# A change to a kernel

A Trainium2 kernel in Tile. Each change is traced through the code before it is run; then its result is given, and at the end why.

## The inputs

From the reference program:

~~~python
D_MODEL = 1024
BATCH = 1
SEQ = 512
DEPTH = 2
GRID_W = 64
CTX_LEN = 256
N_MIXERS = 3
Q_BLOCK = 128
ROPE_THETA = 10000.0
NORM_EPS = 1e-6
N_MOD = 6
MLA_HEADS = 8
MLA_Q_LORA = 512
MLA_KV_LORA = 256
MLA_NOPE = 128
MLA_ROPE = 64
MLA_V = 128
CONV_WIDTH = 3
CONV_DIM = D_MODEL
GQA_HEADS = 16
GQA_KV_HEADS = 8
GQA_HEAD_DIM = 128
MOE_GROUPS = 4
MOE_EXPERTS_PER_GROUP = 8
MOE_EXPERTS = MOE_GROUPS * MOE_EXPERTS_PER_GROUP
MOE_TOP_K = 2
MOE_FF = 512
MOE_BLOCK = 128
kernel_name = "hybrid_mla_conv_gqa_hier_moe_dit"
~~~

The reference program's inputs, by name, type and shape:

~~~text
x: float32 [1, 512, 1024]
c: float32 [1, 1024]
ctx: float32 [1, 256, 1024]
c_ctx: float32 [1024]
w_mod: float32 [2, 1024, 6144]
b_mod: float32 [2, 6144]
norm_mix_g: float32 [2, 1024]
norm_ffn_g: float32 [2, 1024]
mla_w_dq: float32 [1, 1024, 512]
mla_g_q: float32 [1, 512]
mla_w_uq: float32 [1, 512, 1536]
mla_w_dkv: float32 [1, 1024, 320]
mla_g_kv: float32 [1, 256]
mla_w_ukv: float32 [1, 256, 2048]
mla_w_o: float32 [1, 1024, 1024]
conv_w_in: float32 [1, 1024, 3072]
conv_w: float32 [1, 3, 1024]
conv_w_out: float32 [1, 1024, 1024]
gqa_w_qkv: float32 [0, 1024, 4096]
gqa_q_norm_g: float32 [0, 128]
gqa_k_norm_g: float32 [0, 128]
gqa_w_o: float32 [0, 2048, 1024]
moe_w_group: float32 [2, 1024, 4]
moe_b_group: float32 [2, 4]
moe_w_expert: float32 [2, 1024, 32]
moe_b_expert: float32 [2, 32]
moe_w_gate: float32 [2, 32, 1024, 512]
moe_w_up: float32 [2, 32, 1024, 512]
moe_w_down: float32 [2, 32, 512, 1024]
final_norm_g: float32 [1024]
~~~

## The kernel

This version passes the check below. Parts that the changes do not touch are left out, as marked.

~~~python
from contextlib import ExitStack
import numpy as np
import concourse.bass as bass
import concourse.tile as tile
from concourse import mybir
from concourse._compat import with_exitstack
F32 = mybir.dt.float32
F32R = mybir.dt.float32r
BF16 = mybir.dt.bfloat16
I32 = mybir.dt.int32
AF = mybir.ActivationFunctionType
ALU = mybir.AluOpType
AX = mybir.AxisListType.X
PSUM = bass.MemoryType.PSUM
P = 128
D = 1024
SEQ = 512
CTX = 256
NKEY = CTX + SEQ
DEPTH = 2
GRID_W = 64
HEADS = 8
ROPE = 64
NOPE = 128
QL = 512
KVL = 256
EXPERTS = 32
GROUPS = 4
PER = 8
# ... lines 30 to 33 left out
TILE = 2048
# ... lines 35 to 37 left out
C_PIDX = C_IOTA + SEQ
C_TIDX = C_PIDX + 1
C_I8 = C_TIDX + 4
C_KEEP = C_I8 + PER
C_TRI = C_KEEP
# ... lines 43 to 46 left out
C_SINQ = C_COSQ + SEQ
C_PERM = C_SINQ + SEQ
C_ALL = C_PERM + P
def _constants():
    pos = np.arange(SEQ)
# ... lines 52 to 57 left out
    k[:, C_IOTA:C_IOTA + SEQ] = np.arange(SEQ)
# ... lines 59 to 67 left out
    for r in range(P):
        a, lo, i = (r % ROPE) // 32, (r % 32) < half, r % half
        k[r, C_COSQ:C_COSQ + SEQ] = cos[a, :, i]
        k[r, C_SINQ:C_SINQ + SEQ] = -sin[a, :, i] if lo else sin[a, :, i]
        k[r + half if lo else r - half, C_PERM + r] = 1.0
    return k
@with_exitstack
def backbone(ctx: ExitStack, tc: tile.TileContext, A, out):
    nc = tc.nc
    sync, act, dve, pool, pe = nc.sync, nc.scalar, nc.vector, nc.gpsimd, nc.tensor
    keep = ctx.enter_context(tc.tile_pool(name="keep", bufs=1))
    xq = ctx.enter_context(tc.tile_pool(name="xq", bufs=2))
    oz = ctx.enter_context(tc.tile_pool(name="oz", bufs=4))
    ws = ctx.enter_context(tc.tile_pool(name="ws", bufs=6))
    def wblk(name, dt=F32):
        return ws.tile([P, TILE], dt, tag="w", name=name)
    def ozblk(name, dt=F32R):
        return oz.tile([P, TILE], dt, tag="oz", name=name)
    def xblk(name, dt=F32):
        return xq.tile([P, TILE], dt, tag="x", name=name)
    def split(hi, lo, src, lo_engine=dve):
        act.copy(hi, src)
        lo_engine.tensor_sub(lo, src, hi.bitcast(F32))
    def mm3(o, ah, al, bh, bl, first, last):
        pe.matmul(o, ah, bh, start=first, stop=False)
        pe.matmul(o, ah, bl, start=False, stop=False)
        pe.matmul(o, al, bh, start=False, stop=last)
    st_kv = ExitStack()
    kv = st_kv.enter_context(tc.tile_pool(name="kv", bufs=1))
    st_c = ExitStack()
    cp_ = st_c.enter_context(tc.tile_pool(name="start", bufs=1))
    craw = cp_.tile([P, 2, 8], F32, name="craw")
    act.dma_start(craw[:, 0, :], A["c"][0].rearrange("(p j) -> p j", p=P))
    act.dma_start(craw[:, 1, :], A["c_ctx"].rearrange("(p j) -> p j", p=P))
    cond = cp_.tile([P, 8, 32], F32, name="cond")
    dve.memset(cond, 0.0)
    for r in range(2):
        act.activation(cond[:, :, r], craw[:, r, :], AF.Silu)
    lat = keep.tile([P, 8], F32, name="lat")
    dve.tensor_copy(lat, cond[:, :, 0])
    bcol, gcol = {}, {}
    def load_columns(l, pool_, eng):
        bcol[l] = pool_.tile([P, 6, 8], F32, name=f"bcol{l}{pool_.name}")
        gcol[l] = pool_.tile([P, 2, 8], F32, name=f"gcol{l}{pool_.name}")
# ... lines 112 to 125 stand in the diff
    ones = keep.tile([P, P], F32, name="ones")
    dve.memset(ones, 1.0)
    nrm = keep.tile([P, 32], F32, name="nrm")
    cw = keep.tile([P, 3, 8], F32, name="cw")
    ones_b = keep.tile([P, P], BF16, name="ones_b")
    dve.memset(ones_b, 1.0)
    tri_b = keep.tile([P, P], BF16, name="tri_b")
    mcol = keep.tile([P, DEPTH, 6, 2, 8], F32, name="mcol")
    R = keep.tile([P, 4, EXPERTS, NTAB], BF16, name="R")
    posm = keep.tile([P, 4, EXPERTS], F32, name="posm")
    novi = keep.tile([1, EXPERTS], I32, name="novi")
    def mod_load(l, g, j):
        wt = wblk(f"wm{l}{g}{j}")
        sync.dma_start(wt, A["w_mod"][l].rearrange("(p j) f -> p j f", j=8)[:, j, g * TILE:(g + 1) * TILE])
        return wt.rearrange("k (v p h q) -> k v h p q", v=2, p=P, h=2)
    def mod_product(mps, mv, j, first, last):
        for i in range(4):
            pe.matmul(mps[32 * i:32 * i + 32, :], cond[:, j, :], mv[:, i // 2, i % 2],
                      start=first, stop=last, tile_position=(0, 32 * i))
    def mod_finish(psum, macc, l, g):
        nr = 2 if (l, g) == (0, 0) else 1
        tps = psum.tile([P, 4, P], F32, tag="s1", name=f"mtp{l}{g}")
        for q in range(4):
            pe.transpose(tps[:, q, :], macc[:, :, q], ident)
        tv = tps.rearrange("p q (v h s) -> p v h q s", v=2, h=2)
        for r in range(nr):
            dve.tensor_add(
                mcol[:, l, 2 * g:2 * g + 2, r, :].rearrange("p v (h q) -> p v h q", h=2),
# ... lines 154 to 157 left out
    def mod_gain(l, v, nr):
        if v in (1, 4):
            for r in range(nr):
                c = mcol[:, l, v, r, :]
                dve.scalar_tensor_tensor(c, c, 1.0, gcol[l][:, 0 if v == 1 else 1, :], op0=ALU.add, op1=ALU.mult)
    def mod_steps(psum, wacc, l, v, h, blk, by_pool):
        mv = {}
        def load(n):
            mv[n] = blk(f"wm{l}{v}{h}{n}").rearrange("p (j f) -> p j f", j=4)
            sync.dma_start(mv[n], A["w_mod"][l].rearrange("(p j) f -> p j f", j=8)[
                :, 4 * n:4 * n + 4, v * D + h * 512:v * D + (h + 1) * 512])
        def step(j):
            w, c = mv[j // 4][:, j % 4], lat[:, j:j + 1]
            if j == 0:
                act.activation(wacc, w, AF.Identity, scale=c)
            elif by_pool:
                if j % 2:
                    dve.tensor_scalar_mul(w, w, c)
                else:
                    act.activation(w, w, AF.Identity, scale=c)
                pool.tensor_add(wacc, wacc, w)
            else:
                dve.scalar_tensor_tensor(wacc, w, c, wacc, op0=ALU.mult, op1=ALU.add)
        def finish():
            ps = psum.tile([P, 8], F32, tag="s1", name=f"mps{l}{v}{h}")
            wv = wacc.rearrange("k (p j) -> k p j", j=8)
            hs = slice(64 * h, 64 * h + 64)
            for j in range(8):
                pe.matmul(ps[hs, j:j + 1], wv[:, :, j], ones[:, :1], start=True, stop=True, tile_position=(0, 64 * h))
            dve.tensor_add(mcol[hs, l, v, 0, :], ps[hs], bcol[l][hs, v, :])
# ... lines 188 to 190 left out
    def diag_rows(diag, col):
        dve.tensor_mul(diag.rearrange("k (p j) -> k p j", j=8),
                       ident.unsqueeze(2).to_broadcast([P, P, 8]),
                       col.unsqueeze(1).to_broadcast([P, P, 8]))
    def rstd_of(sp, ss, n, dim, name, within=None):
        if within is None:
            v, s, r, t = (sp.tile([P, n], F32, tag=f"r{k}{n}", bufs=4 if k == "r" else 2, name=name + k) for k in "vsrt")
        else:
            v, s, r, t = (within[:, k * n:(k + 1) * n] for k in range(4))
        dve.tensor_scalar(v, ss, 1.0 / dim, EPS, op0=ALU.mult, op1=ALU.add)
        act.activation(s, v, AF.Sqrt)
        dve.reciprocal(r, s)
        dve.tensor_mul(t, r, r)
        dve.tensor_mul(t, t, v)
        dve.tensor_scalar(t, t, -0.5, 1.5, op0=ALU.mult, op1=ALU.add)
        dve.tensor_mul(r, r, t)
        return r
    def sq_sum(dst, src, width, junk):
        act.activation(junk[:, :width], src, AF.Square, accum_out=dst)
    def norms(srcs, junk):
        r = []
        def start():
            act.activation(nrm[:, 31:], ones[:, :1], AF.Sqrt)
        def root(i):
            n, at = (3, 1)[i], 15 * i
            v = rstd_of(None, nrm[:, at:at + n], n, D, "", nrm[:, at + n:])
            r.extend(v[:, k:k + 1] for k in range(n))
        def step(i):
            at = 15 * (i // 3) + i % 3
            sq_sum(nrm[:, at:at + 1], srcs[i], D, junk(i))
# ... lines 221 to 223 left out
    def transposed(tp, src):
        v = src.rearrange("t (p j) -> t j p", j=8)
        for j in range(8):
            pe.transpose(tp[:, j, :], v[:, j, :], ident)
    gates = {(l, e, i): None for l in range(DEPTH) for e in range(EXPERTS) for i in range(4)}
    downs = {}
    def load_gates(l, n, blk):
        e, h, w = n // 4, n % 4 // 2, ("moe_w_gate", "moe_w_up")[n % 2]
        if e < EXPERTS:
            b = blk(f"gu{l}_{n}", F32).rearrange("p (j f) -> p j f", j=4)
            sync.dma_start(b, A[w][l, e].rearrange("(p j) f -> p j f", j=8)[:, 4 * h:4 * h + 4, :])
            gates[l, e, n % 4] = b
    def load_down(l, e):
        if e < EXPERTS:
            downs[l, e] = []
            for h in range(2):
                b = wblk(f"d{l}_{e}_{h}").rearrange("p (q f) -> p q f", q=2)
                sync.dma_start(b, A["moe_w_down"][l, e][256 * h:256 * h + 256].rearrange("(q p) f -> p q f", q=2))
                downs[l, e].append(b)
    def wo_half(w, nm, dh, rawblk, blk):
        wv = w.rearrange("(k p) f -> p k f", p=P)
        raws, hi, lo, steps = [], [], [], []
        def load():
            for kh in range(2):
                raw = rawblk(f"wo{nm}{dh}{kh}")
                sync.dma_start(raw.rearrange("p (k f) -> p k f", k=4),
                               wv[:, 4 * kh:4 * kh + 4, dh * 512:(dh + 1) * 512])
                raws.append(raw)
        def make(kh, k):
            if k == 0:
                hi.append(blk(f"woh{nm}{dh}{kh}", F32R))
                lo.append(blk(f"wol{nm}{dh}{kh}", F32R))
            s = slice(k * 512, (k + 1) * 512)
# ... lines 257 to 261 left out
    def out_projection(psum, sp, l, hi, lo, halves, x, big, within, per_tile):
# ... lines 263 to 265 left out
        gps = psum.tile([P, D], F32, tag="s2", name=f"g1ps{l}")
# ... lines 267 to 271 left out
        for dh in range(2):
            wh, wl = halves[dh]
            for t in range(4):
                ps = psum.tile([P, 512], F32, tag="s1", name=f"op{l}{dh}{t}")
# ... lines 276 to 284 left out
                xs = x[t][:, dh * 512:(dh + 1) * 512]
                dve.tensor_add(xs, xs, tmp)
                per_tile(dh, t)
    def router_parts(psum, sp, l, x, big):
        NL = GROUPS + EXPERTS
# ... lines 290 to 292 left out
        bias = sp.tile([P, NL], F32, tag="bge", name=f"bge{l}")
# ... lines 294 to 303 left out
        def norm(t):
# ... lines 305 to 307 left out
            xn = hold["xn"][:, t % 2]
            ss = sp.tile([P, 1], F32, tag="ss1", bufs=4, name=f"fs{l}{t}")
# ... lines 310 to 323 left out
        def turn(t):
            tp = hold[t] = psum.tile([P, 8, P], F32, tag="s2", name=f"ftp{l}{t}")
            transposed(tp, hold["xn"][:, t % 2])
        def turned(t):
            tp, fT = hold[t], hold["fT"][:, t % 2]
# ... lines 329 to 334 left out
        def logits(t):
            fT = hold["fT"][:, t % 2]
            ps = psum.tile([P, P], F32, tag="s1", name=f"lgp{l}{t}")
# ... lines 338 to 341 left out
            pt = psum.tile([P, NL], F32, tag="s1", name=f"lgt{l}{t}")
            pe.transpose(pt, lT[:NL], ident[:NL, :NL])
            act.copy(lg[:, t, :], pt)
        def route():
# ... lines 346 to 367 left out
            gq, gh, gk = new(4, GROUPS), new(4, GROUPS), new(4)
# ... lines 369 to 411 left out
            pp = psum.tile([P, 4, EXPERTS], F32, tag="s1", name=f"pp{l}")
# ... lines 413 to 415 left out
            cp = psum.tile([1, EXPERTS], F32, tag="s1", name=f"cp{l}")
# ... lines 417 to 454 left out
    def moe(l, x, big, part, weights, start, step):
        with ExitStack() as st:
            psum = st.enter_context(tc.tile_pool(name=f"mps{l}", bufs=1, space=PSUM))
# ... lines 458 to 489 left out
            def fetch(pt, dst, js, tag, evac=True, bank="xt"):
# ... lines 491 to 496 left out
                def out_():
                    for j in js:
                        act.activation(dst[:, j, :], xt[:, j - js[0], :], AF.Identity,
                                       bias=mcol[:, l, 3, 0, j:j + 1], scale=mcol[:, l, 4, 0, j:j + 1])
# ... lines 501 to 515 left out
            def h_T(n, tag):
                c = FF * n // P
                tp = psum.tile([P, 256], F32, tag="ht", name=f"htp{l}_{tag}")[:, :c]
# ... lines 519 to 540 left out
            def combine(ns, tag):
                for n in ns:
# ... lines 543 to 545 left out
                    xs = x[t][:, 512 * h:512 * h + 512]
                    dve.tensor_add(xs, xs, cps)
            def block(e, pos, first, tag):
                pt = onehot(pos, first, 1, tag)
                xr = psum.tile([P, 512], F32, tag="xt", name=f"xr{l}_{tag}")
# ... lines 551 to 560 left out
                for j in range(4):
                    for h in range(2):
                        k = 4 * h + j
                        act.activation(xTo[:, k, :], tx[:, j, h], AF.Identity,
                                       bias=mcol[:, l, 3, 0, k:k + 1], scale=mcol[:, l, 4, 0, k:k + 1])
                slo, hTo = ys[:, :256], ys[:, 256:]
                for q in range(2):
                    c = slice(q * P, (q + 1) * P)
                    gu = psum.tile([P, 2, P], F32, tag="o" if q == 0 else "c", bufs=1 if q == 0 else 3, name=f"gu{l}_{tag}{q}")
# ... lines 570 to 580 left out
                for q in range(2):
                    c = slice(q * P, (q + 1) * P)
                    tp = psum.tile([P, P], F32, tag="xt", name=f"htp{l}_{tag}{q}")
                    pe.transpose(tp, slo[:, c], ident)
                    act.copy(hTo[:, c], tp)
# ... lines 586 to 591 left out
                cs = [slice(q * 256, (q + 1) * 256) for q in range(2)]
                for c in cs:
                    dve.scalar_tensor_tensor(ys[:, c], y[:, c], tab[:, EXPERTS, 1:2], g2[:, c], op0=ALU.mult, op1=ALU.mult)
                    act.copy(y0[:64, c], ys[:64, c])
                    act.copy(y1[64:, c], ys[64:, c])
# ... lines 597 to 599 left out
                for q, c in enumerate(cs):
                    for t in range(4):
                        cps = psum.tile([P, 2, 256], F32, tag="c", bufs=3, name=f"c{l}_{tag}_{t}{q}")
                        for h in range(2):
                            pe.matmul(cps[:, h], ohs[:, t * P:(t + 1) * P], yst[:, h, c], start=True, stop=True)
                        xs = x[t].rearrange("k (h f) -> k h f", h=2)[:, :, c]
                        dve.tensor_add(xs, xs, cps)
# ... lines 607 to 618 left out
            def tables(b):
                es = slice(b * NB, (b + 1) * NB)
# ... lines 621 to 632 left out
            diag_rows(diag, mcol[:, l, 5, 0, :])
            for n in (8, 9, 10):
                load_gates(l, n, wgt)
            def first(n):
                rest(n)
                rest1(n)
                gps = psum.tile([P, 512], F32, tag="c", bufs=3, name=f"g2ps{l}n{n}")
                for h in range(2):
                    pe.matmul(gps[64 * h:64 * h + 64, :], ones[:, :64], diag[:, h * 512:(h + 1) * 512],
                              start=True, stop=True, tile_position=(0, 64 * h))
                act.copy(g2, gps)
# ... lines 644 to 665 left out
            for e in range(EXPERTS):
                b = e // NB
                nv = nc.values_load(novi[0:1, e:e + 1], min_val=0, max_val=SEQ // SLOTS)
# ... lines 669 to 687 left out
    QW = NOPE + ROPE
    KW = KVL + ROPE
    scale = float(QW ** -0.5)
    st_ps = ExitStack()
    psum_ = st_ps.enter_context(tc.tile_pool(name="ps0", bufs=1, space=PSUM))
    class _PS:
        def __init__(self, p, n2, n1):
            self.p, self.n = p, {"s2": n2, "s1": n1}
        def tile(self, shape, dt, tag, name):
            return self.p.tile(shape, dt, tag=tag, name=name, bufs=self.n[tag])
    ps0 = _PS(psum_, 2, 4)
    ckT = [kv.tile([P, 2, NKEY], F32R, name=f"ckT{i}") for i in range(2)]
# ... lines 700 to 827 stand in the diff
                    dve.tensor_copy(kpe[:, t, c, :], o[:, KVL:])
            else:
                v = o[:, KVL:].rearrange("t (a h i) -> t a h i", a=2, h=2)
                at = (t - 2) * 32
                ct = ks[:, C_COST - C_KEEP + at:C_COST - C_KEEP + at + 32].rearrange("t (a i) -> t a i", a=2)
                sn = ks[:, C_SINT - C_KEEP + at:C_SINT - C_KEEP + at + 32].rearrange("t (a i) -> t a i", a=2)
                tm = sp.tile([P, 4, 2, 16], F32, tag="ktm", bufs=2, name=f"ktm{t}")
                dve.tensor_mul(tm[:, 0], v[:, :, 0, :], ct)
                dve.tensor_mul(tm[:, 1], v[:, :, 1, :], sn)
                dve.tensor_mul(tm[:, 2], v[:, :, 0, :], sn)
                dve.tensor_mul(tm[:, 3], v[:, :, 1, :], ct)
                for c in range(2):
                    kv_ = kpe[:, t, c, :].rearrange("t (a h i) -> t a h i", a=2, h=2)
# ... lines 841 to 872 stand in the diff
    with tc.tile_pool(name="att", bufs=1) as sp:
        cosq = kq[:, C_COSQ - C_START:C_COSQ - C_START + SEQ]
        sinq = kq[:, C_SINQ - C_START:C_SINQ - C_START + SEQ]
        permr = sp.tile([P, P], F32R, name="permr")
# ... lines 877 to 907 stand in the diff
            ps = ps0.tile([P, SEQ], F32, tag="s1", name=f"q{h}")
            for j in range(4):
                mm3(ps, uH[:, j, h % 2, :], uL[:, j, h % 2, :], cqT[0][:, j, :], cqT[1][:, j, :], j == 0, j == 3)
            qn[h] = sp.tile([P, 2, SEQ], F32R, tag="qn", bufs=2, name=f"qn{h}")
            split(qn[h][:, 0], qn[h][:, 1], ps)
        def q_rope(hp):
            uH, uL = uq[hp]
            ps = ps0.tile([P, SEQ], F32, tag="s1", name=f"qrp{hp}")
            for j in range(4):
                mm3(ps, uH[:, j, 2, :], uL[:, j, 2, :],
                    cqT[0][:, j, :], cqT[1][:, j, :], j == 0, j == 3)
            rr = sp.tile([P, 2, SEQ], F32R, tag="rr", name=f"rr{hp}")
            split(rr[:, 0], rr[:, 1], ps)
            rot = sp.tile([P, 2, SEQ], F32, tag="rot", name=f"rot{hp}")
            dve.tensor_mul(rot[:, 0], ps, cosq)
            return rr, rot
        def q_swap(hp, rr, rot):
            sw = ps0.tile([P, SEQ], F32, tag="s1", name=f"sw{hp}")
# ... lines 926 to 930 left out
            q = sp.tile([P, 3, SEQ], F32R, tag="qr", bufs=2, name=f"qr{hp}")
            act.copy(q[:64, 0], rt[:64])
            act.copy(q[64:, 1], rt[64:])
            act.copy(q[64:, 0], rt[:64])
            act.copy(q[:64, 1], rt[64:])
# ... lines 936 to 938 left out
        def values(hp, n):
            kvS = ukv[hp]
            if n == 0:
                for h in range(2):
                    vS[2 * hp + h] = sp.tile([P, 2, 6, P], F32R, tag="v", bufs=3, name=f"v{hp}{h}")
            ps = ps0.tile([P, 2, 2, P], F32, tag="s1", name=f"v{hp}_{n}")
            for i in range(2):
                tt = slice((2 * n + i) * P, (2 * n + i + 1) * P)
                for j in range(2):
                    mm3(ps[:, i], ckT[0][:, j, tt], ckT[1][:, j, tt], kvS[:, 0, j, :, 1, :], kvS[:, 1, j, :, 1, :], j == 0, j == 1)
            for h in range(2):
                v = vS[2 * hp + h]
                split(v[:, 0, 2 * n:2 * n + 2], v[:, 1, 2 * n:2 * n + 2], ps[:, :, h])
        def keys(h):
            kvS = ukv[h // 2]
            kT[h] = sp.tile([P, 2, NKEY], F32R, tag="kT", bufs=2, name=f"kT{h}")
            for lo_, hi_ in ((0, 512), (512, NKEY)):
                kps = ps0.tile([P, 512], F32, tag="s1", name=f"k{h}{lo_}")[:, :hi_ - lo_]
                for j in range(2):
                    mm3(kps, kvS[:, 0, j, h % 2, 0, :], kvS[:, 1, j, h % 2, 0, :],
                        ckT[0][:, j, lo_:hi_], ckT[1][:, j, lo_:hi_], j == 0, j == 1)
                split(kT[h][:, 0, lo_:hi_], kT[h][:, 1, lo_:hi_], kps)
        cols = (slice(0, 512), slice(512, NKEY))
        prob, pT = {}, {}
        def scores(u):
            h, qt = u // 4, u % 4
            qs = slice(qt * P, (qt + 1) * P)
            hs = slice(64 * (h % 2), 64 * (h % 2) + 64)
            kr = kB if h % 2 else kA
            k, q, r = kT[h], qn[h], qr[h // 2]
            s = ps0.tile([P, D], F32, tag="s2", name=f"s{u}")
            ops = ((q[:, 0, qs], lambda c: k[:, 0, c]), (q[:, 0, qs], lambda c: k[:, 1, c]),
                   (q[:, 1, qs], lambda c: k[:, 0, c]), (r[:, h % 2, qs], lambda c: kr[:, c]),
                   (r[hs, 2, qs], lambda c: kr[hs, c]))
            for n, (lt, rt) in enumerate(ops):
                for c in cols:
                    pe.matmul(s[:, c], lt, rt(c), start=n == 0, stop=n == 4)
            return s
# ... lines 977 to 988 stand in the diff
            sm = prob[u][1]
            dve.reciprocal(sm, sm)
            d = diags[u % 2]
            dve.tensor_scalar_mul(d, ident, sm)
            prob[u] = (prob[u][0], d)
        def prob_T(u):
            if u % 2 == 0:
                pT[u // 2] = sp.tile([P, 2, 6, 256], F32R, tag="pT", name=f"pT{u // 2}")
            t = pT[u // 2]
            p, d = prob[u]
            qq = slice(u % 2 * P, (u % 2 + 1) * P)
            out_ = []
            for k3 in range(2):
                tp = ps0.tile([P, 3, P], F32, tag="s1", name=f"ptp{u}{k3}")
                for k in range(3):
                    pe.matmul(tp[:, k, :], p[:, (3 * k3 + k) * P:(3 * k3 + k + 1) * P], d, start=True, stop=True)
                out_.append((t[:, 0, 3 * k3:3 * k3 + 3, qq], t[:, 1, 3 * k3:3 * k3 + 3, qq], tp))
            return out_
        def attend(f):
            h = f // 2
            if h % 2 == 0 and f % 2 == 0:
                oT[h // 2] = ozblk(f"oT{h // 2}").rearrange("p (w h t) -> p w h t", w=2, h=2)
            av = ps0.tile([P, 256], F32, tag="s1", name=f"av{f}")
            for k in range(6):
                mm3(av, vS[h][:, 0, k, :], vS[h][:, 1, k, :], pT[f][:, 0, k, :], pT[f][:, 1, k, :], k == 0, k == 5)
# ... lines 1014 to 1022 stand in the diff
        def rope_b(hp):
            q_swap(hp, *hold[hp])
        wo = [None, None]
        for hp in range(4):
            u = 8 * hp
            if hp:
                side[u] += [lambda hp=hp, n=n: values(hp, n) for n in range(2)]
                side[u + 3].append(lambda hp=hp: values(hp, 2))
            side[u + 1].append(lambda h=2 * hp + 1: keys(h))
            side[u + 2].append(lambda h=2 * hp + 1: q_nope(h))
            if hp < 3:
                side[u + 2].insert(0, lambda hp=hp: load_pair(hp + 1))
                side[u + 3].append(lambda hp=hp: split_q(hp + 1))
                side[u + 4].append(lambda hp=hp: rope_a(hp + 1))
                side[u + 5].append(lambda hp=hp: rope_b(hp + 1))
                side[u + 5].append(lambda hp=hp: split_kv(hp + 1))
                side[u + 6].append(lambda hp=hp: keys(2 * hp + 2))
                side[u + 7].append(lambda hp=hp: q_nope(2 * hp + 2))
        waccs = (wacc, iota)
        halves = [mod_steps(ps0, waccs[i % 2], *lv, i % 2, wblk, True)
                  for i, lv in enumerate((l, v) for l, v in [(0, v) for v in range(2, 6)] + [(1, v) for v in range(2)]
                                         for _ in range(2))]
        for n in range(96):
            u = 1 + n * 30 // 96
            if n % 4 == 0:
                side[u - 1].append(lambda n=n: halves[n // 8][0](n % 8 // 4))
            side[u].append(lambda n=n: halves[n // 8][1](n % 8))
# ... lines 1050 to 1057 left out
        for u in range(32 + 2):
# ... lines 1059 to 1061 left out
            if u >= 4 and u % 2 == 0:
                todo_.append(attend(u // 2 - 2))
# ... lines 1064 to 1067 left out
            if todo_ and u % 2:
                split(*todo_.pop(0))
            if u < 32:
                soft(u, s, m)
            for f in todo_:
                split(*f)
# ... lines 1074 to 1077 left out
            if u == 28:
                wo[0] = wo_half(A["mla_w_o"][0], 0, 0, wblk, wblk)
# ... lines 1080 to 1083 left out
        split(*attend(15))
# ... lines 1085 to 1087 left out
    ps0 = _PS(st_ps.enter_context(tc.tile_pool(name="psb", bufs=1, space=PSUM)), 2, 4)
    sync.dma_start(iota, A["consts"][:, C_IOTA:C_IOTA + SEQ])
    bigp = ctx.enter_context(tc.tile_pool(name="big", bufs=12))
    def big(name, dt=F32):
        return bigp.tile([P, TILE * 4 // mybir.dt.size(dt)], dt, tag="blk", name=name)
    def finish_mixer(psum, sp, l, hi, lo, w, first_half, x):
        load1, steps1, h1, l1 = wo_half(w, l, 1, wblk, big)
# ... lines 1095 to 1116 left out
        out_projection(psum, sp, l, hi, lo, ((first_half[2], first_half[3]), (h1, l1)), x, big, within, per_tile)
# ... lines 1118 to 1130 left out
    x1 = load_x("xb")
    with tc.tile_pool(name="sm0", bufs=1) as sp:
        part, rest = finish_mixer(ps0, sp, 0, lambda k: oT[k // 2][:, 0, k % 2, :], lambda k: oT[k // 2][:, 1, k % 2, :],
                     A["mla_w_o"][0], wo[0], x1)
# ... lines 1135 to 1138 left out
    with tc.tile_pool(name="ps1", bufs=1, space=PSUM) as psum_:
        ps1 = _PS(psum_, 2, 4)
        with tc.tile_pool(name="sm1", bufs=1) as sp:
            win = A["conv_w_in"][0].rearrange("(p j) f -> p j f", j=8)
            raws = {}
            def load_in(mq):
                for s in (1, 2, 0):
                    for h in range(2):
                        raw = wblk(f"wi{mq}{s}{h}")
                        sync.dma_start(raw.rearrange("p (j f) -> p j f", j=4),
                                       win[:, 4 * h:4 * h + 4, s * D + mq * 512:s * D + (mq + 1) * 512])
                        raws[mq, s, h] = raw.rearrange("p (j m c) -> p j m c", j=4, m=4)
# ... lines 1151 to 1162 left out
            def turn(i):
                tp = ps1.tile([P, 8, P], F32, tag="s2", name=f"ytp{i}")
# ... lines 1165 to 1179 left out
            def mod1(j):
                raw = xT1[j // 4][:, j % 4, :]
# ... lines 1182 to 1204 left out
                    cps[s] = ps1.tile([P, SEQ], F32, tag="s1", name=f"bcu{mm}{s}")
# ... lines 1206 to 1241 left out
        with tc.tile_pool(name="sm1b", bufs=1) as sp:
# ... lines 1243 to 1261 left out
def kernel(**inputs):
# ... lines 1263 to 1266 left out
    for name in _INS:
        a = np.ascontiguousarray(inputs[name])
        arrays[f"in_{name}_dram"] = a
        args[name] = nc.dram_tensor(f"in_{name}_dram", a.shape, mybir.dt.from_np(a.dtype), kind="ExternalInput").ap()
    k = _constants()
    arrays["consts_dram"] = k
    args["consts"] = nc.dram_tensor("consts_dram", k.shape, F32, kind="ExternalInput").ap()
# ... lines 1274 to 1280 left out
~~~

## The check

Each version is built for the chip and then run in the instruction-level simulator with its race detector on. The run must end, and the outputs must be finite and agree with the reference within bounds. A version can fail by a data race, a semaphore race, a deadlock, NaN or inf, wrong values, a read of memory that it has not written, or a refusal by the build. The simulator fills memory that was never written with NaN and refuses most reads of bytes that still belong to an earlier tile. Tile gives a tile its slot at its first write; tiles of one tag take their slots in the order in which the code first writes them, while other ready work may be reordered; a deadlock over slots is found when the kernel is built. The race detector takes semaphore waits and drains, with what follows from them, as order. Queue order serves between TensorE's matmuls and transposes, except in the row-tile case below; on another engine it does not order a compute instruction's write after an earlier compute instruction's read, whatever the distance. It also counts as data races, when nothing orders them, two engines on one PSUM bank and 32-partition quadrant, reads included; two matmuls from different row tiles of one tiling mode into one bank and quadrant; and two Pool instructions in which different Q7 cores both read or both write the same 16 partitions, the cores being counted from each operand's start partition. A wait on an engine's compute instruction covers its earlier compute instructions. Most reads of SBUF or PSUM bytes last written under another tensor's name are refused, padding included.

## Change 1, to the kernel above

~~~diff
--- before.py
+++ after.py
@@ -112,14 +112,16 @@
         eng.dma_start(bcol[l], A["b_mod"][l].rearrange("(v p j) -> p v j", v=6, p=P))
         eng.dma_start(gcol[l][:, 0], A["norm_mix_g"][l].rearrange("(p j) -> p j", p=P))
         eng.dma_start(gcol[l][:, 1], A["norm_ffn_g"][l].rearrange("(p j) -> p j", p=P))
-    def load_x(name):
+    def load_x(name, after_first=lambda: None):
         b = [xblk(f"{name}{i}") for i in range(2)]
-        for i in range(2):
-            sync.dma_start(b[i].rearrange("p (t d) -> p t d", t=2),
-                           A["x"][0, i * 256:(i + 1) * 256].rearrange("(t p) d -> p t d", p=P))
-        return [b[t // 2][:, t % 2 * D:(t % 2 + 1) * D] for t in range(4)]
+        xs = [b[t // 2][:, t % 2 * D:(t % 2 + 1) * D] for t in range(4)]
+        for t in range(4):
+            sync.dma_start(xs[t], A["x"][0, t * P:(t + 1) * P])
+            if t == 0:
+                after_first()
+        return xs
     kc = keep.tile([P, C_KEEP], F32, name="kc")
-    sync.dma_start(kc, A["consts"][:, :C_KEEP])
+    x0 = load_x("xa", lambda: sync.dma_start(kc, A["consts"][:, :C_KEEP]))
     ident = kc[:, C_ID:C_ID + P]
     iota = kc[:, C_IOTA:C_IOTA + SEQ]
     i8 = kc[:, C_I8:C_I8 + PER]
@@ -700,128 +702,140 @@
     kA = kv.tile([P, NKEY], F32R, name="kA")
     kB = kv.tile([P, NKEY], F32R, name="kB")
     kq = kv.tile([P, C_ALL - C_START], F32, name="kq")
+    rq = kv.tile([P, 2, 4], F32, name="rq")
+    cqT = [xblk(f"cqT{i}", F32R).rearrange("p (j t) -> p j t", j=4) for i in range(2)]
+    raws, uq, ukv = {}, {}, {}
+    def load_pair(hp):
+        a, b = wblk(f"wu{hp}")[:, :8 * QW], wblk(f"wk{hp}")[:, :1024]
+        sync.dma_start(a.rearrange("p (j f) -> p j f", j=4),
+                       A["mla_w_uq"][0].rearrange("(j p) f -> p j f", p=P)[:, :, hp * 2 * QW:(hp + 1) * 2 * QW])
+        sync.dma_start(b.rearrange("p (j f) -> p j f", j=2),
+                       A["mla_w_ukv"][0].rearrange("(j p) f -> p j f", p=P)[:, :, hp * 512:(hp + 1) * 512])
+        raws[hp] = (a, b)
+    def split_q(hp):
+        a = raws[hp][0]
+        uH, uL = wblk(f"uH{hp}", F32R)[:, :8 * QW], wblk(f"uL{hp}", F32R)[:, :8 * QW]
+        av = a.rearrange("p (j h c) -> p j h c", j=4, h=2)
+        uH, uL = (x.rearrange("p (j g c) -> p j g c", j=4, g=3) for x in (uH, uL))
+        for j in range(4):
+            split(uH[:, j, 2, :].rearrange("p (h c) -> p h c", h=2), uL[:, j, 2, :].rearrange("p (h c) -> p h c", h=2),
+                  av[:, j, :, NOPE:], dve)
+            split(uH[:, j, 0:2, :], uL[:, j, 0:2, :], av[:, j, :, :NOPE], pool)
+        uq[hp] = (uH, uL)
+    def split_kv(hp):
+        b = raws[hp][1]
+        kvS = wblk(f"kvS{hp}", F32R)
+        for j in range(2):
+            s = slice(j * 512, (j + 1) * 512)
+            split(kvS[:, s], kvS[:, 1024 + j * 512:1024 + (j + 1) * 512], b[:, s], dve)
+        ukv[hp] = kvS.rearrange("p (w j h s c) -> p w j h s c", w=2, j=2, h=2, s=2)
     with st_c:
         sp = cp_
-        x0 = load_x("xa")
-        cx = sp.tile([P, 2, D], F32, name="cx")
-        sync.dma_start(cx, A["ctx"][0].rearrange("(t p) d -> p t d", p=P))
+        cx = wblk("cx").rearrange("p (t d) -> p t d", t=2)
+        for t in range(2):
+            sync.dma_start(cx[:, t], A["ctx"][0, t * P:(t + 1) * P])
+        mv = [mod_load(0, 0, j) for j in range(8)]
+        wdkv, wdq = [], []
+        for h in range(2):
+            raw = wblk(f"wdkv{h}")[:, :4 * KW].rearrange("p (j f) -> p j f", j=4)
+            sync.dma_start(raw, A["mla_w_dkv"][0].rearrange("(p j) f -> p j f", j=8)[:, 4 * h:4 * h + 4, :])
+            wdkv.append(raw)
+        for h in range(2):
+            raw = wblk(f"wdq{h}").rearrange("p (j f) -> p j f", j=4)
+            sync.dma_start(raw, A["mla_w_dq"][0].rearrange("(p j) f -> p j f", j=8)[:, 4 * h:4 * h + 4, :])
+            wdq.append(raw)
         ks = sp.tile([P, C_START - C_KEEP], F32, name="ks")
-        mv = [mod_load(0, 0, j) for j in range(8)]
-        wdq, wdkv = [], []
-        for h in range(2):
-            raw = wblk(f"wdq{h}")
-            sync.dma_start(raw.rearrange("p (j f) -> p j f", j=4),
-                           A["mla_w_dq"][0].rearrange("(p j) f -> p j f", j=8)[:, 4 * h:4 * h + 4, :])
-            wdq.append(raw)
         sync.dma_start(ks, A["consts"][:, C_KEEP:C_START])
         sync.dma_start(kq, A["consts"][:, C_START:])
-        gq = sp.tile([P, QL], F32, name="gq")
-        sync.dma_start(gq, A["mla_g_q"][0].partition_broadcast(P))
         gkv = sp.tile([P, KVL], F32, name="gkv")
         sync.dma_start(gkv, A["mla_g_kv"][0].partition_broadcast(P))
-        with nc.allow_non_contiguous_dma(reason="3 x 1024 taps"):
+        gq = sp.tile([P, 4], F32, name="gq")
+        with nc.allow_non_contiguous_dma(reason="512 gains, 3 x 1024 taps"):
+            act.dma_start(gq, A["mla_g_q"][0].rearrange("(m p) -> p m", p=P))
             act.dma_start(cw, A["conv_w"][0].rearrange("w (m p) -> p w m", p=P))
         for l in range(DEPTH):
             load_columns(l, kv, act)
+        def eblk(name, dt=F32R):
+            return sp.tile([P, TILE], dt, tag="e", bufs=4, name=name)
         xTl = sp.tile([P, 8, SEQ], F32, name="xTl")
-        xTc = sp.tile([P, 8, CTX], F32, name="xTc")
+        xTc = eblk("xTc", F32).rearrange("p (j t) -> p j t", j=8)
+        junk = sp.tile([P, D], F32, name="junk")
         dve.tensor_copy(R[:, :, :, 0], kc[:, C_PIDX:C_PIDX + 1].unsqueeze(1).to_broadcast([P, 4, EXPERTS]))
         dve.tensor_copy(R[:, :, :, 1], kc[:, C_TIDX:C_TIDX + 4].unsqueeze(2).to_broadcast([P, 4, EXPERTS]))
+        xsrc = x0 + [cx[:, 0], cx[:, 1]]
+        xss, xr, xtp = [], [], []
+        def x_square(i):
+            xss.append(sp.tile([P, 1], F32, tag="xss", bufs=4, name=f"xss{i}"))
+            sq_sum(xss[i], xsrc[i], D, junk)
+        def x_root(i):
+            xr.append(rstd_of(sp, xss[i], 1, D, f"xr{i}"))
+        def x_turn(i):
+            xtp.append(ps0.tile([P, 8, P], F32, tag="s2", name=f"xtp{i}"))
+            transposed(xtp[i], xsrc[i])
+        def x_turned(i):
+            if i < 4:
+                dve.tensor_copy(xTl[:, :, i * P:(i + 1) * P], xtp[i])
+            else:
+                act.copy(xTc[:, :, (i - 4) * P:(i - 3) * P], xtp[i])
+        x_square(0)
+        x_square(1)
+        x_root(0)
+        for i in range(6):
+            if i + 2 < 6:
+                x_square(i + 2)
+            if i + 1 < 6:
+                x_root(i + 1)
+            dve.tensor_scalar_mul(xsrc[i], xsrc[i], xr[i])
+            if i < 4:
+                x_turn(i)
+            if 0 < i < 5:
+                x_turned(i - 1)
+        mps = ps0.tile([P, 512], F32, tag="s1", name="mps00")
         macc = sp.tile([P, P, 4], F32, name="macc")
-        mps = ps0.tile([P, 512], F32, tag="s1", name="mps00")
-        xsrc = x0 + [cx[:, 0], cx[:, 1]]
-        xn = [sp.tile([P, D], F32, tag="xn", bufs=2, name=f"xn{i}") for i in range(6)]
-        for g in ((0, 1), (2, 3), (4, 5)):
-            ss = sp.tile([P, 2], F32, tag="ss2", bufs=2, name=f"xss{g[0]}")
-            for i in g:
-                sq_sum(ss[:, i % 2:i % 2 + 1], xsrc[i], D, xn[i])
-            r = rstd_of(sp, ss, 2, D, f"xr{g[0]}")
-            for i in g:
-                dve.tensor_scalar_mul(xn[i], xsrc[i], r[:, i % 2:i % 2 + 1])
-                tp = ps0.tile([P, 8, P], F32, tag="s2", name=f"xtp{i}")
-                transposed(tp, xn[i])
-                if i < 4:
-                    dve.tensor_copy(xTl[:, :, i * P:(i + 1) * P], tp)
-                else:
-                    act.copy(xTc[:, :, (i - 4) * P:(i - 3) * P], tp)
-        for j in range(6):
-            mod_product(mps, mv[j], j, j == 0, False)
-        for j in (6, 7):
-            mod_product(mps, mv[j], j, False, j == 7)
+        for j in range(8):
+            mod_product(mps, mv[j], j, j == 0, j == 7)
+            if j == 5:
+                x_turn(4)
+        x_turn(5)
+        x_turned(4)
+        x_turned(5)
         dve.tensor_copy(macc, mps.rearrange("k (p q) -> k p q", q=4))
         mod_finish(ps0, macc, 0, 0)
         dve.tensor_copy(tri_b, ks[:, C_TRI - C_KEEP:C_TRI - C_KEEP + P])
         aHl = [ozblk(f"aHl{i}").rearrange("p (j t) -> p j t", j=4) for i in range(2)]
         aLl = [ozblk(f"aLl{i}").rearrange("p (j t) -> p j t", j=4) for i in range(2)]
-        aHc = sp.tile([P, 8, CTX], F32R, name="aHc")
-        aLc = sp.tile([P, 8, CTX], F32R, name="aLc")
-        def modulated(hi, lo, raw, l, r, j, eng=dve):
-            dve.tensor_scalar(raw, raw, mcol[:, l, 1, r, j:j + 1], mcol[:, l, 0, r, j:j + 1], op0=ALU.mult, op1=ALU.add)
-            split(hi, lo, raw, eng)
-        cq = [ps0.tile([P, 512], F32, tag="s1", name=f"cq{i}") for i in range(4)]
-        wqH, wqL = [], []
-        for h in range(2):
-            wqH.append(wblk(f"wqH{h}", F32R))
-            wqL.append(wblk(f"wqL{h}", F32R))
-            for j in range(4):
-                s = slice(j * 512, (j + 1) * 512)
-                modulated(aHl[h][:, j, :], aLl[h][:, j, :], xTl[:, 4 * h + j, :], 0, 0, 4 * h + j)
-                split(wqH[h][:, s], wqL[h][:, s], wdq[h][:, s], pool if j % 2 else dve)
-                for t in range(4):
-                    mm3(cq[t], aHl[h][:, j, t * P:(t + 1) * P], aLl[h][:, j, t * P:(t + 1) * P],
-                        wqH[h][:, s], wqL[h][:, s], h == 0 and j == 0, h == 1 and j == 3)
-            raw = wblk(f"wdkv{h}")[:, :4 * KW]
-            sync.dma_start(raw.rearrange("p (j f) -> p j f", j=4),
-                           A["mla_w_dkv"][0].rearrange("(p j) f -> p j f", j=8)[:, 4 * h:4 * h + 4, :])
-            wdkv.append(raw)
-        wkH, wkL = [], []
-        for h in range(2):
-            for j in range(4):
-                modulated(aHc[:, 4 * h + j, :], aLc[:, 4 * h + j, :], xTc[:, 4 * h + j, :], 0, 1, 4 * h + j)
-            wkH.append(wblk(f"wkH{h}", F32R)[:, :4 * KW])
-            wkL.append(wblk(f"wkL{h}", F32R)[:, :4 * KW])
-            for j in range(2):
-                s = slice(j * 2 * KW, (j + 1) * 2 * KW)
-                split(wkH[h][:, s], wkL[h][:, s], wdkv[h][:, s], pool if j % 2 else dve)
-        cqT = [xblk(f"cqT{i}", F32R).rearrange("p (j t) -> p j t", j=4) for i in range(2)]
-        cns = [None] * 4
-        def cq_norms():
-            ss = sp.tile([P, 4], F32, name="cqss")
-            for t in range(4):
-                cns[t] = sp.tile([P, QL], F32, tag="cqn", bufs=4, name=f"cqn{t}")
-                sq_sum(ss[:, t:t + 1], cq[t], QL, cns[t])
-            r = rstd_of(sp, ss, 4, QL, "cqr")
-            for t in range(4):
-                dve.scalar_tensor_tensor(cns[t], cq[t], r[:, t:t + 1], gq, op0=ALU.mult, op1=ALU.mult)
-        def cq_T(t):
-            tp = ps0.tile([P, 4, P], F32, tag="s1", name=f"cqtp{t}")
-            for j in range(4):
-                pe.transpose(tp[:, j, :], cns[t].rearrange("t (p j) -> t j p", j=4)[:, j, :], ident)
-            ts_ = slice(t * P, (t + 1) * P)
-            split(cqT[0][:, :, ts_], cqT[1][:, :, ts_], tp)
+        aHc = eblk("aHc").rearrange("p (j t) -> p j t", j=8)
+        aLc = eblk("aLc").rearrange("p (j t) -> p j t", j=8)
+        wkS = [wblk(f"wkS{n}", F32R)[:, :6 * KW].rearrange("p (w j f) -> p w j f", w=2, j=3) for n in range(3)]
+        wqS = []
+        def mod_x(raw, r, j):
+            dve.tensor_scalar(raw, raw, mcol[:, 0, 1, r, j:j + 1], mcol[:, 0, 0, r, j:j + 1], op0=ALU.mult, op1=ALU.add)
+        def split_wk(j):
+            split(wkS[j // 3][:, 0, j % 3], wkS[j // 3][:, 1, j % 3], wdkv[j // 4][:, j % 4], pool)
+        def split_wq(j):
+            if j % 2 == 0:
+                wqS.append(eblk(f"wqS{j // 2}").rearrange("p (w j f) -> p w j f", w=2, j=2))
+            split(wqS[j // 2][:, 0, j % 2], wqS[j // 2][:, 1, j % 2], wdq[j // 4][:, j % 4], pool)
+        ckv = [ps0.tile([P, 512], F32, tag="s1", name=f"ckv{t}")[:, :KW] for t in range(2)]
+        def ckv_mm(t, j):
+            if t < 2:
+                a, b = aHc[:, j, t * P:(t + 1) * P], aLc[:, j, t * P:(t + 1) * P]
+            else:
+                u = slice((t - 2) * P, (t - 1) * P)
+                a, b = aHl[j // 4][:, j % 4, u], aLl[j // 4][:, j % 4, u]
+            mm3(ckv[t], a, b, wkS[j // 3][:, 0, j % 3], wkS[j // 3][:, 1, j % 3], j == 0, j == 7)
         kpe = sp.tile([P, 6, 2, ROPE], F32, name="kpe")
-        ckn = [None] * 6
-        def ckv_mm(t, ps):
-            o = ps[:, t % 2, :KW]
-            for j in range(8):
-                if t < 2:
-                    a, b = aHc[:, j, t * P:(t + 1) * P], aLc[:, j, t * P:(t + 1) * P]
-                else:
-                    u = slice((t - 2) * P, (t - 1) * P)
-                    a, b = aHl[j // 4][:, j % 4, u], aLl[j // 4][:, j % 4, u]
-                s = slice(j % 4 * KW, (j % 4 + 1) * KW)
-                mm3(o, a, b, wkH[j // 4][:, s], wkL[j // 4][:, s], j == 0, j == 7)
-            return o
-        def ckv_norm(p, os):
-            ss = sp.tile([P, 2], F32, tag="ss2", bufs=2, name=f"ckss{p}")
-            for i in range(2):
-                ckn[2 * p + i] = sp.tile([P, KVL], F32, tag="cn", bufs=3, name=f"ckn{2 * p + i}")
-                sq_sum(ss[:, i:i + 1], os[i][:, :KVL], KVL, ckn[2 * p + i])
-            r = rstd_of(sp, ss, 2, KVL, f"ckr{p}")
-            for i in range(2):
-                dve.scalar_tensor_tensor(ckn[2 * p + i], os[i][:, :KVL], r[:, i:i + 1], gkv, op0=ALU.mult, op1=ALU.mult)
-            for i in range(2):
-                k_rope(2 * p + i, os[i])
+        ckn = {}
+        def ckv_norm(ts_):
+            ss = sp.tile([P, 2], F32, tag="ss2", bufs=2, name=f"ckss{ts_[0]}")
+            for i, t in enumerate(ts_):
+                ckn[t] = sp.tile([P, KVL], F32, tag="cn", bufs=4, name=f"ckn{t}")
+                sq_sum(ss[:, i:i + 1], ckv[t][:, :KVL], KVL, ckn[t])
+            r = rstd_of(sp, ss, 2, KVL, f"ckr{ts_[0]}")
+            for i, t in enumerate(ts_):
+                dve.scalar_tensor_tensor(ckn[t], ckv[t][:, :KVL], r[:, i:i + 1], gkv, op0=ALU.mult, op1=ALU.mult)
+            for t in ts_:
+                k_rope(t, ckv[t])
         def k_rope(t, o):
             if t < 2:
                 for c in range(2):
@@ -841,32 +855,87 @@
                     pool.tensor_sub(kv_[:, :, 0, :], tm[:, 0], tm[:, 1])
                     pool.tensor_add(kv_[:, :, 1, :], tm[:, 2], tm[:, 3])
         def ckv_T(t):
-            tp = ps0.tile([P, 2, P], F32, tag="s1", name=f"cktp{t}")
-            for j in range(2):
-                pe.transpose(tp[:, j, :], ckn[t].rearrange("t (p j) -> t j p", j=2)[:, j, :], ident)
-            ts_ = slice(t * P, (t + 1) * P)
+            tp = ps0.tile([P, 2, 2 * P], F32, tag="s1", name=f"cktp{t}")
+            for i in range(2):
+                for j in range(2):
+                    pe.transpose(tp[:, j, i * P:(i + 1) * P], ckn[t + i][:, j * P:(j + 1) * P], ident)
+            ts_ = slice(t * P, (t + 2) * P)
             split(ckT[0][:, :, ts_], ckT[1][:, :, ts_], tp)
-        cq_norms()
-        for p in range(3):
-            ps = ps0.tile([P, 2, 512], F32, tag="s2", name=f"ckv{p}")
-            os = [ckv_mm(2 * p + i, ps) for i in range(2)]
-            if p:
-                for i in range(2):
-                    cq_T(2 * p - 2 + i)
-                for i in range(2):
-                    ckv_T(2 * p - 2 + i)
-            ckv_norm(p, os)
-        for i in range(2):
-            ckv_T(4 + i)
+        mod_x(xTc[:, 0, :], 1, 0)
+        for j in range(8):
+            split_wk(j)
+            if j < 7:
+                mod_x(xTc[:, j + 1, :], 1, j + 1)
+            split(aHc[:, j, :], aLc[:, j, :], xTc[:, j, :])
+            for t in range(2):
+                ckv_mm(t, j)
+        for j in range(2):
+            split_wq(j)
+        mod_x(xTl[:, 0, :], 0, 0)
+        lat4 = [ps0.tile([P, 2, 512], F32, tag="s2", name=f"ckvl{i}") for i in range(2)]
+        ckv += [lat4[i // 2][:, i % 2, :KW] for i in range(4)]
+        cq = [ps0.tile([P, 512], F32, tag="s1", name=f"cq{m}") for m in range(4)]
+        def cq_mm(m, j):
+            ms = slice(m * P, (m + 1) * P)
+            mm3(cq[m], wqS[j // 2][:, 0, j % 2, ms], wqS[j // 2][:, 1, j % 2, ms],
+                aHl[j // 4][:, j % 4, :], aLl[j // 4][:, j % 4, :], j == 0, j == 7)
+        sqq = [sp.tile([P, SEQ], F32, tag="sqq", bufs=4, name=f"sqq{m}") for m in range(4)]
+        def cq_evac(m):
+            act.activation(cqT[0][:, m, :], cq[m], AF.Identity, scale=gq[:, m:m + 1])
+            act.activation(sqq[m], cq[m], AF.Square)
+            dve.scalar_tensor_tensor(cqT[1][:, m, :], cq[m], gq[:, m:m + 1], cqT[0][:, m, :].bitcast(F32),
+                                     op0=ALU.mult, op1=ALU.subtract)
+        for j in range(8):
+            if j < 7:
+                mod_x(xTl[:, j + 1, :], 0, j + 1)
+            if j < 6:
+                split_wq(j + 2)
+            split(aHl[j // 4][:, j % 4, :], aLl[j // 4][:, j % 4, :], xTl[:, j, :])
+            if j == 0:
+                ckv_norm((0, 1))
+            if j == 4:
+                load_pair(0)
+            if j < 6:
+                for t in range(2, 6):
+                    ckv_mm(t, j)
+                for m in range(2):
+                    cq_mm(m, j)
+            if j == 1:
+                ckv_T(0)
+            if j == 2:
+                for m in (2, 3):
+                    for i in range(3):
+                        cq_mm(m, i)
+            elif 2 < j < 6:
+                for m in (2, 3):
+                    cq_mm(m, j)
+        for p in (2, 4):
+            for t in (p, p + 1):
+                for j in (6, 7):
+                    ckv_mm(t, j)
+            ckv_norm((p, p + 1))
+        for m in range(4):
+            for j in (6, 7):
+                cq_mm(m, j)
+            cq_evac(m)
+        split_q(0)
+        split_kv(0)
+        for t in (2, 4):
+            ckv_T(t)
         kps = ps0.tile([P, D], F32, tag="s2", name="kps")
         for t in range(6):
             pe.transpose(kps[:, t * P:(t + 1) * P], kpe[:, t].rearrange("t c i -> t (c i)"), ident)
-        kpf = sp.tile([P, NKEY], F32, tag="xn", bufs=2, name="kpf")
-        dve.tensor_copy(kpf, kps[:, :NKEY])
         act.copy(kA[:64], kps[:64, :NKEY])
         act.copy(kB[64:], kps[64:, :NKEY])
-        dve.tensor_sub(kB[:64], kpf[:64], kA[:64].bitcast(F32))
-        dve.tensor_sub(kA[64:], kpf[64:], kB[64:].bitcast(F32))
+        dve.tensor_sub(kB[:64], kps[:64, :NKEY], kA[:64].bitcast(F32))
+        dve.tensor_sub(kA[64:], kps[64:, :NKEY], kB[64:].bitcast(F32))
+        rps = ps0.tile([P, 4], F32, tag="s1", name="rps")
+        for t in range(4):
+            for m in range(4):
+                pe.matmul(rps[:, t:t + 1], sqq[m][:, t * P:(t + 1) * P], ones[:, :1], start=m == 0, stop=m == 3)
+        r = rstd_of(sp, rps, 4, QL, "cqr")
+        for i in range(2):
+            dve.tensor_scalar(rq[:, i], r, scale * (1 - 2 * i), 0.0, op0=ALU.mult, op1=ALU.add)
     st_ps.close()
     st_ps = ExitStack()
     ps0 = _PS(st_ps.enter_context(tc.tile_pool(name="psa", bufs=1, space=PSUM)), 1, 6)
@@ -877,31 +946,6 @@
         wacc = sp.tile([P, 512], F32, name="wacc")
         dve.tensor_copy(permr, kq[:, C_PERM - C_START:C_PERM - C_START + P])
         oT = [None] * 4
-        raws, uq, ukv = {}, {}, {}
-        def load_pair(hp):
-            a, b = wblk(f"wu{hp}")[:, :8 * QW], wblk(f"wk{hp}")[:, :1024]
-            sync.dma_start(a.rearrange("p (j f) -> p j f", j=4),
-                           A["mla_w_uq"][0].rearrange("(p j) f -> p j f", j=4)[:, :, hp * 2 * QW:(hp + 1) * 2 * QW])
-            sync.dma_start(b.rearrange("p (j f) -> p j f", j=2),
-                           A["mla_w_ukv"][0].rearrange("(p j) f -> p j f", j=2)[:, :, hp * 512:(hp + 1) * 512])
-            raws[hp] = (a, b)
-        def split_q(hp):
-            a = raws[hp][0]
-            uH, uL = wblk(f"uH{hp}", F32R)[:, :8 * QW], wblk(f"uL{hp}", F32R)[:, :8 * QW]
-            av = a.rearrange("p (j h c) -> p j h c", j=4, h=2)
-            uH, uL = (x.rearrange("p (j g c) -> p j g c", j=4, g=3) for x in (uH, uL))
-            for j in range(4):
-                split(uH[:, j, 2, :].rearrange("p (h c) -> p h c", h=2), uL[:, j, 2, :].rearrange("p (h c) -> p h c", h=2),
-                      av[:, j, :, NOPE:], dve)
-                split(uH[:, j, 0:2, :], uL[:, j, 0:2, :], av[:, j, :, :NOPE], pool)
-            uq[hp] = (uH, uL)
-        def split_kv(hp):
-            b = raws[hp][1]
-            kvS = wblk(f"kvS{hp}", F32R)
-            for j in range(2):
-                s = slice(j * 512, (j + 1) * 512)
-                split(kvS[:, s], kvS[:, 1024 + j * 512:1024 + (j + 1) * 512], b[:, s], dve)
-            ukv[hp] = kvS.rearrange("p (w j h s c) -> p w j h s c", w=2, j=2, h=2, s=2)
         qn, qr, kT, vS = {}, {}, {}, {}
         def q_nope(h):
             uH, uL = uq[h // 2]
@@ -977,12 +1021,12 @@
         def greatest(u, s):
             m = sp.tile([P, 1], F32, tag="m", bufs=2, name=f"m{u}")
             dve.tensor_reduce(m, s[:, :NKEY], axis=AX, op=ALU.max)
-            dve.tensor_scalar_mul(m, m, -scale)
+            dve.tensor_mul(m, m, rq[:, 1, u % 4:u % 4 + 1])
             return m
         def soft(u, s, m):
             p = sp.tile([P, NKEY], F32, tag="p", bufs=3, name=f"p{u}")
             sm = sp.tile([P, 1], F32, tag="sm", bufs=2, name=f"sm{u}")
-            act.activation(p, s[:, :NKEY], AF.Exp, bias=m, scale=scale, accum_out=sm)
+            act.activation(p, s[:, :NKEY], AF.Exp, bias=m, scale=rq[:, 0, u % 4:u % 4 + 1], accum_out=sm)
             prob[u] = (p, sm)
         diags = (posm.rearrange("p t e -> p (t e)"), sp.tile([P, P], F32, name="diag"))
         def normalize(u):
@@ -1014,9 +1058,6 @@
             hf = slice(f % 2 * 256, (f % 2 + 1) * 256)
             return oT[h // 2][:, 0, h % 2, hf], oT[h // 2][:, 1, h % 2, hf], av
         side = {u: [] for u in range(34)}
-        load_pair(0)
-        split_q(0)
-        split_kv(0)
         hold = {}
         def rope_a(hp):
             hold[hp] = q_rope(hp)
~~~

### Trace

1. Hunks in order.
 - `load_x` gains `after_first` and issues four 128-row DMAs into two "x" tiles. `x0` is loaded early, with `kc` after its first piece.
 - `rq` is new in `kv`. `cqT`, `load_pair`, `split_q` and `split_kv` move up, and weight rows become "(j p)".
 - `cx` moves to tag "w" (6 slots). The `wdkv` and `wdq` loads are queued early, and `gq` becomes [P, 4].
 - New tag "e" (4 slots of 8 KiB): `xTc`, `aHc`, `aLc`, `wqS0..3`. `junk` replaces `xn`.
 - `cq` is computed transposed, with `sqq`, `cq_evac`, `rps` and `rq`. `ckv` goes in two s1 tiles and two s2 tiles.
 - `ckv_T` works on pairs, and `kpf` is dropped.
 - `greatest` and `soft` take the row scale from `rq`.

2. Tag "x". `xa0` and `xa1` hold both slots; `cqT0` and `cqT1` get theirs at first write, in `cq_evac(0)`. Does anything read `x0` after that? `x_turn(3)` is its last reader, before `mod_product`, and the mixer reloads through `load_x("xb")`. `kc` is a keep tile declared before the lambda runs, and `ident` is read only by later transposes. In `xs[t]`, `b[t // 2][:, t % 2 * D:...]` covers four disjoint halves, one DMA each. Closed.

3. Tag "w", first writes in order: cx, mv0..mv7, wdkv0, wdkv1, wdq0, wdq1, wkS0, wkS1, wkS2, wu0, wk0, uH0, uL0, kvS0. cx and mv0..mv4 fill six slots. Does mv5 wait on cx, whose last reader `x_turn(5)` follows `mod_product(7)`? Slots come from a free pool, and mv0 is free after `mod_product(0)`, so mv5 takes that one, mv6 mv1's, mv7 mv2's. `mod_product` needs no later load. The four weight loads take slots of mv3 onward.

4. Next in "w": wdkv0, wdkv1, wdq0, wdq1, wkS0, wkS1 make six. wkS2 is first written by `split_wk(6)`, and wdkv0 is finished after `split_wk(3)`. `load_pair(0)` at j=4 needs two slots: wdkv1 is free after `split_wk(7)`, wdq0 after `split_wq(3)`, issued at main j=1. uH0, uL0 and kvS0 come after the loop, when wdq1 and all wkS are done; wkS2's last readers, `ckv_mm(t, 7)`, precede `split_q(0)`. None of these releases depends on a tile that is waiting. No cycle.

5. Tag "e". xTc, aHc, aLc and wqS0 fill four (`split_wq(0)` follows the context loop). wqS1 at `split_wq(2)`, j=0, takes the slot of xTc, last read by the context split j=7. wqS2 at j=2 and wqS3 at j=4 take aHc and aLc, last read by `ckv_mm(1, 7)`. That is earlier in code, so it closes. wkS[2] leaves its third j unwritten; j=6,7 index 0 and 1, so it is never read.

6. PSUM s1, four banks. mps00 and the `mod_finish` tile are released first. Then ckv0, ckv1, and at j=0 cq0, cq1: four. At j=1 `cktp0` needs a bank; `ckv_norm((0, 1))` with `k_rope` at j=0 releases both ckv0 and ckv1. At j=2 cq2 takes the second, and cq3 waits for the `split` of cktp0, already issued. Do the DVE or ACT instructions that free these wait on cq3? They need only ckv0, ckv1 and cktp0. Closed. cktp2, cktp4 and rps follow `cq_evac`.

7. PSUM s2, two slots of two banks. xtp(i) is drained by `x_turned(i)` after `x_turn(i+1)` and before `x_turn(i+2)`; `x_turned(3)` runs at i=4, before `x_turn(4)` at j=5. lat4[0] and lat4[1] then hold both slots until `ckv_norm((2, 3))` and `((4, 5))`; `kps` comes after. Each of the four latent groups has its own bank, so one group's start flag clears no other's bits (the Trainium skill's PSUM page: the clear covers the written bank and quadrants).

8. Accumulation of cq. m=0,1: j=0..5 in the loop, then 6,7. m=2,3: i=0,1,2 at j=2, then 3,4,5, then 6,7. Start at 0, stop at 7, each j once. The same holds for `ckv_mm(t, j)`, t=2..5. In `rps`, column t's group m=0..3 finishes before column t+1 starts in the same bank; a completed sum keeps its data when bits are cleared, because only bits are cleared.

9. Layout. `wqS[..., ms]` as stationary gives features m*128+p on partitions and tokens on the free axis. `gq` "(m p) -> p m" and `mla_w_uq` "(j p) f" use that same index. `ckv_T` transposes `ckn[..][:, j * P:(j + 1) * P]`, feature j*128+p, matching `mla_w_ukv` "(j p) f"; gkv multiplies before, in natural order. For t=0,2,4 the output slice t*P..(t+2)*P covers 768 keys. `wdq` and `wdkv` keep "(p j)", matching `transposed`. Closed.

10. Is the deferred norm right? q is now g times raw cq, without the row root-mean-square. Rope and up-projection are linear, so each score row lacks only r of its token. `rps[:, t]` sums the squares over 512 features for tokens t*128+p, and `rstd_of(sp, rps, 4, QL, ...)` gives r. rq[:,0]=scale*r, rq[:,1]=-scale*r. `soft(u)` has qt=u%4 and reads column u%4 on the same token partitions. r is positive, so the max times -scale*r is the right bias. The squares are of raw `cq[m]`, before the gain, as the norm demands. `side` work never alters rq.

11. Operand legality. `cq_evac` runs ACT with PSUM input and a [P,1] scale; DVE then takes one PSUM tensor, one pointer and one SBUF tensor. `kB[:64]` from `kps[:64]` and `kA[:64]` has one PSUM input and start partition 0; the other half starts at 64 throughout. ACT and DVE share those banks, and Tile orders engines on a bank. Pool gets only SBUF operands from partition 0. `soft` has pointer bias and pointer scale, which ACTIVATE accepts.

12. Small tiles. xss has bufs=4 and at most three live; root values at most two. cn has four: ckn0, ckn1 are freed by `ckv_T(0)` at j=1, before ckn4. `junk` is rewritten by ACT under Tile's dependencies. In-place `tensor_scalar_mul(xsrc[i], ...)` follows `x_square(i)`. Python scope: the moved functions use no `sp`, and `raws` is rebound only after the last `load_pair`.

13. Space in the start pool: removed cx 8, xTc 8, xn 8, aHc and aLc 16, cqn 8, gq 2 KiB; added e 32, junk 4, sqq 8, one cn 1 KiB. 50 removed against 45 added: it shrinks, while `rq` adds a few bytes to `kv`.

14. No fault was found. The riskiest new accesses are wkS2 as a seventh concurrent "w" tile, closed by `split_wk(3)` ending wdkv0, and cq3 as a fifth s1 tile, closed by the split in `ckv_T(0)`. The forecast is a pass; the remaining doubt is scheduling of slots and lines left out.

Verdict before the run: it passes the check (chance of passing: 82 in 100).

### Result

The version passed the check.

## Why change 1 passed

A near version deadlocked:

~~~text
DeadlockException: Deadlock detected!
Tile wkS0_363 (needed by I-370, InstTensorCopy from kernel.py::89) is waiting for a slot of tag 'w' of pool 'ws' (bufs=6); all of that tag's slots are held by wdkv0_133, wdkv1_135, wdq0_137, wdq1_139, wk0_160, wu0_159.
If the tiles on a line above must be live at the same time, raise bufs= for their tag or give some of them another tag.
  line 1316, in kernel: with tile.TileContext(nc) as tc:
~~~

From that version to this one:

~~~diff
--- before.py
+++ after.py
@@ -756,5 +756,4 @@
         for l in range(DEPTH):
             load_columns(l, kv, act)
-        load_pair(0)
         def eblk(name, dt=F32R):
             return sp.tile([P, TILE], dt, tag="e", bufs=4, name=name)
@@ -895,4 +894,6 @@
             if j == 0:
                 ckv_norm((0, 1))
+            if j == 4:
+                load_pair(0)
             if j < 6:
                 for t in range(2, 6):
~~~

The place most likely to break is tag "w" with its six slots. `wdkv0`, `wdkv1`, `wdq0` and `wdq1` take four and are released only by `split_wk` and `split_wq`. In the code `split_wk(0)` writes `wkS0` before any of them ends. The line that keeps this right is `load_pair(0)` under `if j == 4:` in the latent loop.

By then all eight `split_wk` calls and `split_wq(0)` to `split_wq(6)` stand earlier in the code. So `wdkv0` has made room for `wkS2`, and `wdkv1` and `wdq0` can make room for `wu0` and `wk0`.

The near version called `load_pair(0)` right after `load_columns`. `wu0` and `wk0` then took the last two slots and kept them until `split_q(0)` and `split_kv(0)`, which follow the whole loop. The message lists exactly these holders: `wdkv0_133, wdkv1_135, wdq0_137, wdq1_139, wk0_160, wu0_159`, with `wkS0_363` waiting. `wkS0` needs a slot; `wdkv0` frees one only after `split_wk(0)` to `split_wk(3)`, the first three of which write `wkS0`; the others end later still in the code.

The deciding rule here, where `tc.manual_schedule()` keeps each engine's instructions in the order written, is that slots are given at first write and in code order within a tag; that rule comes from the stated check, and the message shows the cycle found at build.

The trace in hindsight. The forecast was right. Step 4 decided it: it counted "wdkv0, wdkv1, wdq0, wdq1, wkS0, wkS1 make six", gave `wkS2` the slot of `wdkv0`, and gave the two tiles of `load_pair(0)` those of `wdkv1` and `wdq0`. The recount agrees, as does the 50 against 45 KiB of step 13. One detail of step 2 is false: `ident` is not read only by transposes, since `diag_rows` and `normalize` read it too; they also come later, so nothing changes. The pass settles step 14's doubt about slots, which the build decides; a run on a chip was not run. Step 14 named `wkS2` and `cq3` as riskiest, while the near run points to the place of `load_pair(0)`, which step 4 had already closed.

To carry over. When a prefetch is moved among tiles of one tag, count the slots held at each first write, and check that the prefetched tiles, held until their late reader, leave one for the tile whose writing lets the older holders end.
